# A change to a kernel

A Trainium2 kernel in raw Bass. Each change is traced through the code before it is run; then its result is given, and at the end why.

## The inputs

From the reference program:

~~~python
D_MODEL = 1024
BATCH = 1
SEQ = 128
DEPTH = 2
DEC_BATCH = 1
DEC_SEQ = 256
PAST_LEN = 128
GRID_W = 64
POS_BASE = 10000.0
N_MIXERS = 2
N_LAYERS_A = (DEPTH + 1) // 2
N_LAYERS_B = DEPTH // 2
N_DIR = 2
CHUNK = 64
HA = 8
DKA = 128
DVA = 128
CONV_K = 3
HB = 8
DKB = 128
DVB = 128
N_EXPERTS = 16
N_GROUPS = 4
EXP_PER_GROUP = N_EXPERTS // N_GROUPS
TOP_K = 2
D_FF = 512
EPS = 1e-6
PA = 2 * HA * DKA + 2 * HA * DVA + 2 * N_DIR * HA
CONV_CH = 2 * HA * DKA + HA * DVA
PB = 2 * HB * DKB + 2 * HB * DVB + 2 * N_DIR * HB
kernel_name = "bidir_gdn_mlstm_prefix_diffusion_step"
~~~

The reference program's inputs, by name, type and shape:

~~~text
x_prompt: float32 [1, 128, 1024]
x_sample: float32 [1, 256, 1024]
state_gdn_S: float32 [1, 1, 2, 8, 128, 128]
state_mlstm_C: float32 [1, 1, 2, 8, 128, 128]
state_mlstm_n: float32 [1, 1, 2, 8, 128]
state_mlstm_m: float32 [1, 1, 2, 8]
c: float32 [1, 1024]
c_ctx: float32 [1024]
ada_w: float32 [2, 1024, 6144]
ada_b: float32 [2, 6144]
norm1_g: float32 [2, 1024]
norm2_g: float32 [2, 1024]
gdn_w_in: float32 [1, 1024, 4128]
gdn_conv_w: float32 [1, 3, 3072]
gdn_a_log: float32 [1, 2, 8]
gdn_dt_bias: float32 [1, 2, 8]
gdn_norm_g: float32 [1, 128]
gdn_w_out: float32 [1, 1024, 1024]
mlstm_w_in: float32 [1, 1024, 4128]
mlstm_gate_b: float32 [1, 2, 2, 8]
mlstm_norm_g: float32 [1, 128]
mlstm_w_out: float32 [1, 1024, 1024]
router_w: float32 [1024, 16]
router_bias: float32 [16]
exp_w_gate: float32 [2, 16, 1024, 512]
exp_w_up: float32 [2, 16, 1024, 512]
exp_w_down: float32 [2, 16, 512, 1024]
final_norm_g: float32 [1024]
~~~

## The kernel

This version passes the check below. Parts that the changes do not touch are left out, as marked.

~~~python
from contextlib import ExitStack
import concourse.bass as bass
import numpy as np
from concourse import mybir
F32 = mybir.dt.float32
I32 = mybir.dt.int32
U32 = mybir.dt.uint32
ALU = mybir.AluOpType
ACT = mybir.ActivationFunctionType
AX_X = mybir.AxisListType.X
P = 128
D = 1024
KD = D // P
T_PROMPT = 128
T_SAMPLE = 256
T = T_PROMPT + T_SAMPLE
NT = T // P
DEPTH = 2
H = 8
N_DIR = 2
NU = N_DIR * NT
CHUNK = 64
NC = T // CHUNK
E = 16
# ... lines 25 to 33 left out
SLOT = 4096
# ... lines 35 to 52 left out
def constants():
# ... lines 54 to 58 left out
    for d in range(N_DIR):
        before = (j <= i) if d == 0 else (j >= i)
# ... lines 61 to 91 left out
class Chain:
    def __init__(self, eng, sem, base=0, turn=None, per=0):
        self.eng, self.sem, self.base, self.turn, self.per, self.n = eng, sem, base, turn, per, 0
    def value(self):
        return self.base + self.n + (0 if self.turn is None else self.turn * self.per)
    def __call__(self, ins):
        ins.then_inc(self.sem, 1)
        self.n += 1
        self.eng.wait_ge(self.sem, self.value())
# ... lines 101 to 105 left out
def program(nc, a):
    with ExitStack() as ctx:
        def sb(name, shape, dt=F32):
            return ctx.enter_context(nc.sbuf_tensor(name, shape, dt))
        def sem(name):
            return ctx.enter_context(nc.semaphore(name))
        def dram(name, shape, dt=F32):
            return nc.dram_tensor(name, shape, dt, kind="Internal").ap()
        bank = ctx.enter_context(nc.psum_tensor("bank", [P, 8, 512], F32))
        slot = sb("slot", [P, 6, SLOT])
        const = sb("const", [P, C_ALL])
        xT = sb("xT", [P, KD, T])
        hnT = sb("hnT", [P, KD, T])
# ... lines 119 to 129 left out
        router = sb("router", [P, KD, E])
# ... lines 131 to 133 left out
        hcol = sb("hcol", [P, 4, NU])
# ... lines 135 to 137 left out
        def take(n, where=None):
            lo = at[0]
            at[0] += n
            assert at[0] <= SCR, at[0]
            return scr[:, lo:lo + n]
# ... lines 143 to 153 left out
        vb = take(NU * P)
        kbe = take(NU * P)
        kend = take(NU * P)
# ... lines 157 to 176 left out
        hn_d = [dram(f"hn_d{i}", [T, D]) for i in range(DEPTH)]
# ... lines 178 to 214 left out
        def ada_product(out, w):
            w = w.rearrange("p (k n) -> p k n", k=KD)
            for k in range(KD):
                mm = nc.tensor.matmul(out, cond[:, k, :], w[:, k, :], start=(k == 0), stop=(k == KD - 1))
            return mm
        def ada_products_pe(pe, g):
            for i in range(GROUP):
                b = g * GROUP + i
                pe.wait_ge(ada_in[ADA_SLOT[b]], 32 if b >= 6 else 16)
                ada_product(bank[0:2, 4 + i, :], slot[:, ADA_SLOT[b], :]).then_inc(ada_used, 1)
# ... lines 225 to 231 left out
        def ada_group_dve(dve, g):
# ... lines 233 to 237 left out
            nc.vector.tensor_tensor(mod_blocks[:, bs], bank[:, 3, 0:GROUP * 8].rearrange("p (b j c) -> p b j c", b=GROUP, j=4),
                                    ada_b_blocks[:, bs].unsqueeze(3).to_broadcast([P, GROUP, 4, 2]),
                                    ALU.add).then_inc(mod_ready, 1)
# ... lines 241 to 246 left out
        def block_norm_act(act, n, after):
# ... lines 248 to 251 left out
            nc.scalar.activation(rs[:, 1, :], bank[:, 0, 0:T], ACT.Ln, bias=eps_col,
                                 scale=1.0 / D).then_inc(rs_ready, 1)
            act.wait_ge(rs_ready, 2 * n + 1)
            nc.scalar.activation(rs[:, 0, :], rs[:, 1, :], ACT.Exp, scale=-0.5).then_inc(rs_ready, 1)
# ... lines 256 to 267 left out
        def block_norm_dve(dve, n):
            dve.wait_ge(rs_ready, 2 * n + 2)
            for k in range(KD):
                for g, lo, hi in SPANS:
                    g_col = gain[:, n, k, g:g + 1] if n < 2 * DEPTH else norm_g[:, n, k:k + 1]
# ... lines 273 to 275 left out
        def residual_dve(dve, n):
            layer, sub = n // 2, n % 2
            for c in range(KD):
                dve.wait_ge(delta_mm, n * KD + c + 1)
                for g, lo, hi in SPANS:
                    nc.vector.scalar_tensor_tensor(
                        out=xT[:, c, lo:hi], in0=bank[:, c, lo:hi], scalar=mod[:, layer, 3 * sub + 2, c, g:g + 1],
                        in1=xT[:, c, lo:hi], op0=ALU.mult, op1=ALU.add).then_inc(moved, 1)
# ... lines 284 to 315 left out
        def gdn_gates_act(act):
# ... lines 317 to 319 left out
            nc.scalar.activation(W[1], W[1], ACT.Exp, scale=-1.0).then_inc(gate_act, 1)
            act.wait_ge(gate_act, 2)
            nc.scalar.activation(W[2], W[1], ACT.Ln, bias=ones[0:R, 0:1]).then_inc(gate_act, 1)
            nc.scalar.activation(row_bias[:, 4:5], row_bias[:, 0:1], ACT.Exp).then_inc(gate_act, 1)
            nc.scalar.activation(W[3], bank[0:R, 1, 0:T], ACT.Exp, scale=-1.0).then_inc(gate_act, 1)
            act.wait_ge(gate_dve, 2)
            nc.scalar.activation(W[10], W[7], ACT.Exp).then_inc(gate_act, 1)
            nc.scalar.activation(W[11], W[9], ACT.Exp).then_inc(gate_act, 1)
# ... lines 328 to 330 left out
        def gdn_gates_dve(dve, step):
            dve.wait_ge(gate_mm, 1)
            nc.vector.tensor_scalar(W[0], bank[0:R, 0, 0:T], row_bias[:, 1:2], None, ALU.add).then_inc(gate_dve, 1)
# ... lines 334 to 347 left out
        def mlstm_gates_act(act):
# ... lines 349 to 351 left out
            nc.scalar.activation(W[2], W[2], ACT.Exp, scale=-1.0).then_inc(gate_act, 1)
# ... lines 353 to 355 left out
            nc.scalar.activation(W[15], W[12], ACT.Exp).then_inc(gate_act, 1)
            nc.scalar.activation(W[16], W[13], ACT.Exp, scale=-1.0).then_inc(gate_act, 1)
            nc.scalar.activation(W[17], W[14], ACT.Exp).then_inc(gate_act, 1)
# ... lines 359 to 362 left out
        def mlstm_gates_dve(dve, step):
            dve.wait_ge(gate_mm, 2)
            step(nc.vector.tensor_scalar(W[0], bank[0:R, 0, 0:T], row_bias[:, 2:3], None, ALU.add))
            nc.vector.tensor_scalar(W[1], bank[0:R, 1, 0:T], row_bias[:, 3:4], None, ALU.add).then_inc(gate_dve, 1)
# ... lines 367 to 415 left out
        g_col = sem("g_col")
# ... lines 417 to 423 left out
        g_tr = sem("g_tr")
        g_kk = sem("g_kk")
        g_tok = sem("g_tok")
        g_inv = sem("g_inv")
# ... lines 428 to 439 left out
        g_ada_in = [sem(f"g_ada_in{i}") for i in range(2)]
        g_ada = sem("g_ada")
# ... lines 442 to 445 left out
        CHAIN_BANK = (0, 1, 6, 7)
# ... lines 447 to 463 left out
        def gdn_pe(pe):
            with pe.Fori(0, H) as h:
                pe.wait_ge(g_w, h * 16 + 16)
                for s in range(4):
                    if s == 2:
                        pe.wait_ge(g_y, h * 2 + 2)
                    for k in range(KD):
                        mm = nc.tensor.matmul(bank[:, s, 0:T], slot[:, 0, (k * 4 + s) * P:(k * 4 + s + 1) * P],
                                              hnT[:, k, :], start=(k == 0), stop=(k == KD - 1))
# ... lines 473 to 475 left out
                    nc.tensor.matmul(bank[:, s, 0:T], ones, square[:, s, :], start=True, stop=True).then_inc(g_ss, 1)
                pe.wait_ge(g_silu, h * 4 + 4)
# ... lines 478 to 489 stand in the diff
                    mm = nc.tensor.matmul(bank[:, 6 + u // NT, t * P:(t + 1) * P], knT[:, t * P:(t + 1) * P],
                                          kbT[:, u * P:(u + 1) * P], start=True, stop=True)
# ... lines 492 to 494 left out
                                          qnT[:, t * P:(t + 1) * P], start=True, stop=True)
                mm.then_inc(g_kk, 1)
                pe.wait_ge(g_ada_in[1], h * 16 + 16)
                ada_product(bank[32:34, 3, :], slot[:, 3, :]).then_inc(g_ada, 1)
                pe.wait_ge(g_tok, h + 1)
                for g in range(N_DIR):
                    pe.wait_ge(g_inv, h * 14 + g + 1)
                    for t in range(NT):
                        u = g * NT + t
                        mm = nc.tensor.transpose(bank[:, 4 + g, t * P:(t + 1) * P], DT[:, u * P:(u + 1) * P], ident)
                    mm.then_inc(g_ips, 1)
                for lev in range(1, LEVELS):
                    pe.wait_ge(g_lev, h * 5 + lev)
                    for g in range(N_DIR):
                        pe.wait_ge(g_inv, h * 14 + 2 * lev + g + 1)
                        for t in range(NT):
                            us = slice((g * NT + t) * P, (g * NT + t + 1) * P)
# ... lines 512 to 514 left out
                    for g in range(N_DIR):
                        pe.wait_ge(g_x, h * 10 + 2 * (lev - 1) + g + 1)
                        for t in range(NT):
                            us = slice((g * NT + t) * P, (g * NT + t + 1) * P)
# ... lines 519 to 531 left out
                for g in range(N_DIR):
                    pe.wait_ge(g_inv, h * 14 + 12 + g + 1)
                    for t in range(NT):
                        us = slice((g * NT + t) * P, (g * NT + t + 1) * P)
# ... lines 536 to 588 left out
        def gdn_act(act):
            with act.Fori(0, H) as h:
                for s in range(3):
                    act.wait_ge(g_proj, h * 4 + s + 1)
                    nc.scalar.activation(qkv[:, s, :], bank[:, s, 0:T], ACT.Identity,
                                         scale=conv_w[:, bass.ds(h, 1), 1, s]).then_inc(g_mid, 1)
# ... lines 595 to 602 left out
                for s in range(2):
# ... lines 604 to 606 left out
                    nc.scalar.activation(rs[:, s, :], rs[:, s, :], ACT.Exp, scale=-0.5).then_inc(g_rs, 1)
                act.wait_ge(cols_ready, 1)
                nc.scalar.activation(hcol[:, :, :].rearrange("p q (d t) -> p q t d", d=N_DIR),
                                     cols[:, :, :, :].rearrange("p q t (d h) -> p q t d h", h=H)[:, :, :, :, bass.ds(h, 1)]
                                     .rearrange("p q t d h -> p q t (d h)"), ACT.Copy).then_inc(g_col, 1)
                act.wait_ge(g_rows, h * 32 + 32)
                nc.scalar.activation(dirs(decay_b), rows_b[:, 0, :, :], ACT.Exp).then_inc(g_col, 1)
                act.wait_ge(g_arg, h * 2 + 2)
                nc.scalar.activation(EM, EM, ACT.Exp).then_inc(g_exp, 1)
                for g in range(N_DIR):
                    act.wait_ge(g_ips, h * 22 + g + 1)
                    nc.scalar.activation(Dm[:, g * T:(g + 1) * T], bank[:, 4 + g, 0:T], ACT.Copy).then_inc(g_inv, 1)
                for lev in range(1, LEVELS):
# ... lines 620 to 622 left out
                    if lev in (1, 2):
                        i = lev - 1
                        act.wait_ge(g_ada, h * 2 + 2)
                        nc.scalar.activation(ada_rows[:, i, :], bank[32 * i:32 * i + 2, 3, :], ACT.Copy).then_inc(g_ada_sb, 1)
                for g in range(N_DIR):
                    act.wait_ge(g_wps, h * 2 + g + 1)
                    nc.scalar.activation(nwT[:, g * T:(g + 1) * T], bank[:, 4 + g, 0:T], ACT.Copy,
                                         scale=-1.0).then_inc(g_w2, 1)
# ... lines 631 to 640 left out
                nc.scalar.activation(rs[:, 0, :], bank[:, 3, 0:T], ACT.Ln, bias=eps_col,
                                     scale=1.0 / P).then_inc(g_ors, 1)
                act.wait_ge(g_ors, h * 3 + 2)
                nc.scalar.activation(rs[:, 0, :], rs[:, 0, :], ACT.Exp, scale=-0.5).then_inc(g_ors, 1)
        def gdn_dve(dve):
            with dve.Fori(0, H) as h:
                step = Chain(dve, g_dve, turn=h, per=GDN_DVE)
                for s in range(3):
                    dve.wait_ge(g_mid, h * 3 + s + 1)
                    def tap(lo, hi, shift, w):
                        return nc.vector.scalar_tensor_tensor(
                            out=qkv[:, s, lo:hi], in0=bank[:, s, lo + shift:hi + shift],
                            scalar=conv_w[:, bass.ds(h, 1), w, s], in1=qkv[:, s, lo:hi],
                            op0=ALU.mult, op1=ALU.add)
# ... lines 655 to 659 left out
                nc.vector.scalar_tensor_tensor(out=qnT, in0=qkv[:, 0, :], scalar=float(P) ** -0.5, in1=rs[:, 0, :],
                                               op0=ALU.mult, op1=ALU.mult).then_inc(g_qk, 1)
                dve.wait_ge(g_rs, h * 4 + 4)
                nc.vector.tensor_tensor(knT, qkv[:, 1, :], rs[:, 1, :], ALU.mult).then_inc(g_qk, 1)
                dve.wait_ge(g_qk, h * 2 + 2)
# ... lines 665 to 670 stand in the diff
                dve.wait_ge(g_lt, h + 1)
                step(nc.vector.tensor_tensor(
                    DT.rearrange("p (d t i) -> p d t i", d=N_DIR, t=NT),
                    LT.rearrange("p (d t i) -> p d t i", d=N_DIR, t=NT),
                    level_mask(0).to_broadcast([P, N_DIR, NT, P]), ALU.mult))
                for g in range(N_DIR):
                    v3 = DT[:, g * T:(g + 1) * T].rearrange("p (t i) -> p t i", t=NT)
# ... lines 678 to 694 stand in the diff
                for lev in range(1, LEVELS):
                    for g in range(N_DIR):
                        gs = slice(g * T, (g + 1) * T)
# ... lines 698 to 700 left out
                        nc.vector.tensor_tensor(DT[:, gs], DT[:, gs], bank[:, 6 + g, 0:T],
                                                ALU.subtract).then_inc(g_inv, 1)
                dve.wait_ge(g_ada_tr, h + 1)
                bs = bass.ds(h * 2 + 2 * GROUP, 2)
                nc.vector.tensor_tensor(mod_blocks[:, bs], bank[:, 3, 0:16].rearrange("p (b j c) -> p b j c", b=2, j=4),
                                        ada_b_blocks[:, bs].unsqueeze(3).to_broadcast([P, 2, 4, 2]),
                                        ALU.add).then_inc(g_mod, 1)
                for ch, j, _, s in STEPS:
                    if s is None:
# ... lines 710 to 715 left out
                    src = bank[:, CHAIN_BANK[ch], P:2 * P]
                    old = state_of(ch, j)
                    if old is None:
                        nc.vector.tensor_copy(new, src).then_inc(g_ssb, 1)
                    else:
# ... lines 721 to 724 left out
                        nc.vector.scalar_tensor_tensor(out=new, in0=old, scalar=decay_b[:, end:end + 1], in1=src,
                                                       op0=ALU.mult, op1=ALU.add).then_inc(g_ssb, 1)
# ... lines 727 to 736 left out
        def gdn_pool(pool):
            with pool.Fori(0, H) as h:
                pool.wait_ge(g_col, h * 2 + 2)
                em4 = EM.rearrange("p (d t i) -> p d t i", d=N_DIR, t=NT)
                nc.gpsimd.tensor_tensor(em4, rows_b[:, 0, :, :].rearrange("p d (t i) -> p d t i", t=NT),
                                        hcol[:, 0, :].rearrange("p (d t o) -> p d t o", d=N_DIR, o=1)
                                        .to_broadcast([P, N_DIR, NT, P]), ALU.subtract).then_inc(g_arg, 1)
# ... lines 744 to 746 left out
                nc.gpsimd.tensor_tensor(em4, em4, incl.rearrange("p d (o i) -> p d o i", o=1)
                                        .to_broadcast([P, N_DIR, NT, P]), ALU.mult).then_inc(g_em, 1)
                pool.wait_ge(g_lt, h + 1)
                for lev in range(1, LEVELS):
                    nc.gpsimd.tensor_tensor(
                        levT[:, lev - 1, :].rearrange("p (d t i) -> p d t i", d=N_DIR, t=NT),
                        LT.rearrange("p (d t i) -> p d t i", d=N_DIR, t=NT),
                        level_mask(lev).to_broadcast([P, N_DIR, NT, P]), ALU.mult).then_inc(g_lev, 1)
                nc.gpsimd.tensor_tensor(dirs(qdT), qnT.unsqueeze(1).to_broadcast([P, N_DIR, T]), dirs(decay_b),
                                        ALU.mult).then_inc(g_qd, 1)
        def gdn_sync(sp):
            def weights(h):
                sp.dma_start(slot[:, 0, :], a["gdn_w"][bass.ds(h, 1), :, :].rearrange("a p n -> p (a n)")).then_inc(g_w, 16)
            def modulations(b, i):
                sp.dma_start(slot[:, 2 + i, :], a["ada_w"][bass.ds(b, 1)].rearrange("a p n -> (a p) n"))\
                    .then_inc(g_ada_in[i], 16)
            def rows_and_states(h):
                for q in range(2):
                    src = rows_d[0, q].rearrange("(d h) t -> h d t", d=N_DIR)[bass.ds(h, 1), :, :]
                    sp.dma_start(rows_b[:, q, :, :], src.to_broadcast([P, N_DIR, T])).then_inc(g_rows, 16)
                src = a["gdn_S"].rearrange("(d h) k v -> h k d v", d=N_DIR)[bass.ds(h, 1)]
                sp.dma_start(Ss[:, :, 0, :], src.rearrange("a k d v -> (a k) d v")).then_inc(g_state, 16)
            def store(h):
                wait_turn(sp, g_ssb, h * 10 + 10, rows_out, 32)
                dst = a["o_S"].rearrange("(d h) k v -> h k d v", d=N_DIR)[bass.ds(h, 1)]
                sp.dma_start(dst.rearrange("a k d v -> (a k) d v"), Sp[:, :, 1, :]).then_inc(g_stored, 16)
# ... lines 773 to 777 left out
            with sp.Fori(0, H - 1) as h:
                wait_turn(sp, g_proj, h * 4 + 4, rows_out, 32)
                weights(h + 1)
                for i in range(2):
                    wait_turn(sp, g_ada, h * 2 + 1 + i, rows_out, 32)
# ... lines 783 to 788 left out
            sp.wait_ge(g_ada, 2 * H)
            wout_sync(sp, 0)
            store(H - 1)
        def wout_sync(sp, layer):
            sp.dma_start(slot[:, 2:4, :], a["w_out"][layer].rearrange("p (s n) -> p s n", s=2)).then_inc(wout_in, 16)
# ... lines 794 to 805 left out
        m_ev = sem("m_ev")
# ... lines 807 to 810 left out
        m_arg = sem("m_arg")
        m_exp = sem("m_exp")
# ... lines 813 to 825 left out
        m_dve = sem("m_dve")
# ... lines 827 to 831 left out
        mqT = take(T)
        mkT = take(T)
        mvT = take(T)
        og = take(T)
        v_aug = take(NT * VA).rearrange("p (t e) -> p t e", t=NT)
        mEM = take(NU * P)
# ... lines 838 to 849 left out
                return Cs[:, d, j, :]
            return None if j == 0 else Cp[:, d, j - 1, :]
# ... lines 852 to 864 stand in the diff
                    for t in range(NT):
                        mm = nc.tensor.transpose(bank[:, b, t * P:(t + 1) * P], src[:, t * P:(t + 1) * P], ident)
                    mm.then_inc(m_tr, 1)
                for t in range(NT):
                    mm = nc.tensor.matmul(bank[:, 6, t * P:(t + 1) * P], mkT[:, t * P:(t + 1) * P],
                                          mqT[:, t * P:(t + 1) * P], start=True, stop=True)
# ... lines 871 to 874 left out
                pe.wait_ge(m_ev, h * 4 + 4)
                for ch, j, s in MCH:
                    if s is None:
# ... lines 878 to 885 left out
            def outputs(h):
# ... lines 887 to 889 left out
                for d in range(N_DIR):
# ... lines 891 to 896 left out
                    for ch, j, _ in MCH:
                        _, dd, cs = CHAINS[ch]
                        C = cell_of(ch, j)
                        if dd != d or C is None:
# ... lines 901 to 905 left out
                        mm = nc.tensor.matmul(bank[:, 6 + d, lo:lo + CHUNK], C[:, P:P + 1].to_broadcast([P, P]), q,
                                              start=False, stop=False, skip_group_check=True)
                mm.then_inc(m_nd, 1)
            def squares_sum(h):
                pe.wait_ge(m_sq, h + 1)
                nc.tensor.matmul(bank[:, 7, 0:T], ones, msq, start=True, stop=True).then_inc(m_ss, 1)
            project(0)
# ... lines 913 to 943 stand in the diff
                act.wait_ge(m_h, h + 1)
                nc.scalar.activation(msq, hs, ACT.Square).then_inc(m_sq, 1)
            def root(h):
                act.wait_ge(m_ss, h + 1)
                nc.scalar.activation(rs[:, 0, :], bank[:, 7, 0:T], ACT.Ln, bias=eps_col,
# ... lines 949 to 972 stand in the diff
                    kw.rearrange("p (d t i) -> p d t i", d=N_DIR, t=NT),
                    bank[:, 4, 0:T].rearrange("p (o t i) -> p o t i", o=1, t=NT).to_broadcast([P, N_DIR, NT, P]),
                    hcol[:, 1, :].rearrange("p (d t o) -> p d t o", d=N_DIR, o=1).to_broadcast([P, N_DIR, NT, P]),
                    ALU.mult).then_inc(m_kw, 1)
                dve.wait_ge(m_state, h * 16 + 16)
                if before is not None:
                    dve.wait_ge(m_stored, before * 16 + 16)
                for ch, j, s in MCH:
                    if s is None:
# ... lines 982 to 988 left out
                    src = bank[:, ch, 0:A1]
                    if old is None:
                        nc.vector.tensor_copy(new, src).then_inc(m_ssb, 1)
                    else:
                        if j > 0:
                            dve.wait_ge(m_ssb, h * 10 + STATE_AT[(ch, j - 1)] + 1)
                        nc.vector.scalar_tensor_tensor(out=new, in0=old[:, 0:A1], scalar=mrows[:, 1, d, end:end + 1],
                                                       in1=src, op0=ALU.mult, op1=ALU.add).then_inc(m_ssb, 1)
                dve.wait_ge(m_em, h + 1)
# ... lines 998 to 1003 stand in the diff
                step(nc.vector.tensor_tensor(dirs(den), dirs(den), mrows[:, 2, :, :], ALU.max))
                step(nc.vector.reciprocal(den, den))
                step(nc.vector.tensor_tensor(dirs(hd), bank[:, 4:6, 0:T], dirs(den), ALU.mult))
                nc.vector.tensor_tensor(hs, hd[:, 0:T], hd[:, T:2 * T], ALU.add).then_inc(m_h, 1)
# ... lines 1008 to 1012 left out
                nc.vector.tensor_tensor(yT[:, bass.ds(h, 1), :].rearrange("p a t -> p (a t)"), hd[:, 0:T], og,
# ... lines 1014 to 1020 left out
        def mlstm_pool(pool):
            with pool.Fori(0, H) as h:
                em4 = mEM.rearrange("p (d t i) -> p d t i", d=N_DIR, t=NT)
                pool.wait_ge(m_col, h + 1)
                pool.wait_ge(m_rows, h * 48 + 48)
                nc.gpsimd.tensor_tensor(em4, hcol[:, 0, :].rearrange("p (d t o) -> p d t o", d=N_DIR, o=1)
                                        .to_broadcast([P, N_DIR, NT, P]),
                                        mrows[:, 0, :, :].rearrange("p d (t i) -> p d t i", t=NT),
                                        ALU.subtract).then_inc(m_arg, 1)
                wait_turn(pool, m_arg, h * 2 + 1, const_in, 16 * CONST_DMAS)
                nc.gpsimd.tensor_scalar(mEM, mEM, 0.0, None, ALU.min).then_inc(m_arg, 1)
                pool.wait_ge(m_exp, h + 1)
                nc.gpsimd.tensor_tensor(em4, em4, incl.rearrange("p d (o i) -> p d o i", o=1)
                                        .to_broadcast([P, N_DIR, NT, P]), ALU.mult).then_inc(m_em, 1)
                pool.wait_ge(m_ev, h * 4 + 1)
                nc.gpsimd.tensor_tensor(dirs(mqd), mqT.unsqueeze(1).to_broadcast([P, N_DIR, T]), mrows[:, 1, :, :],
                                        ALU.mult).then_inc(m_qd, 1)
        def mlstm_sync(sp):
            def weights(h):
                sp.dma_start(slot[:, 0, :], a["mlstm_w"][bass.ds(h, 1), :, :].rearrange("a p n -> p (a n)")).then_inc(m_w, 16)
            def rows_and_states(h):
                for q in range(3):
                    src = rows_d[1, q].rearrange("(d h) t -> h d t", d=N_DIR)[bass.ds(h, 1), :, :]
                    sp.dma_start(mrows[:, q, :, :], src.to_broadcast([P, N_DIR, T])).then_inc(m_rows, 16)
                src = a["mlstm_C"].rearrange("(d h) k v -> h k d v", d=N_DIR)[bass.ds(h, 1)]
                sp.dma_start(Cs[:, :, 0, 0:A1], src.rearrange("a k d v -> (a k) d v")).then_inc(m_state, 16)
            def store(h):
                wait_turn(sp, m_ssb, h * 10 + 10, rows_out, 80)
                dst = a["o_C"].rearrange("(d h) k v -> h k d v", d=N_DIR)[bass.ds(h, 1)]
                sp.dma_start(dst.rearrange("a k d v -> (a k) d v"), Cp[:, :, 1, 0:A1]).then_inc(m_stored, 16)
# ... lines 1051 to 1053 left out
            with sp.Fori(0, H - 1) as h:
                wait_turn(sp, m_proj, h * 4 + 4, rows_out, 80)
                weights(h + 1)
                store(h)
                wait_turn(sp, m_h, h + 1, rows_out, 80)
# ... lines 1059 to 1065 stand in the diff
        hid = take(FF)
        hidT = take(FF)
        ysb = take(D)
        NE3 = NT * E
        rt = [take(NE3) for _ in range(9)]
# ... lines 1071 to 1074 left out
        r16 = [take(E) for _ in range(3)]
        more_f = take(MAX_MORE * E)
# ... lines 1077 to 1083 left out
        n_more = sb("n_more", [1, 1], I32)
        pass_f = sb("pass_f", [P, N_PASSES])
        pass_expert = sb("pass_expert", [1, N_PASSES], I32)
# ... lines 1087 to 1093 stand in the diff
        e_count = sem("e_count")
        e_pos = sem("e_pos")
        e_place = sem("e_place")
# ... lines 1097 to 1109 left out
        w_gate = [slot[:, 0, :].rearrange("p (k f) -> p k f", k=KD), slot[:, 5, :].rearrange("p (k f) -> p k f", k=KD)]
        w_up = [slot[:, 1, :].rearrange("p (k f) -> p k f", k=KD), slot[:, 2, :].rearrange("p (k f) -> p k f", k=KD)]
        w_down = [slot[:, 4, :].rearrange("p (k n) -> p k n", k=KF), slot[:, 3, :].rearrange("p (k n) -> p k n", k=KF)]
        def passes(eng, layer):
            eng.wait_ge(e_place, 2 * layer + 2)
            more = eng.value_load(n_more[0:1, 0:1], min_val=0, max_val=MAX_MORE - 1)
            return eng.snap(more + more % 2 + E)
# ... lines 1117 to 1134 stand in the diff
            for t in range(NT):
                for tt in range(t):
                    nc.tensor.matmul(bank[:, 6, t * E:(t + 1) * E], ones, cnt[:, tt, :], start=(tt == 0), stop=False)
                nc.tensor.matmul(bank[:, 6, t * E:(t + 1) * E], before, cnt[:, t, :], start=(t == 0), stop=True)
            for t in range(NT):
                mm = nc.tensor.matmul(bank[:, 6, NT * E:(NT + 1) * E], ones, cnt[:, t, :], start=(t == 0),
# ... lines 1141 to 1144 left out
            for k in range(2):
                mm = nc.tensor.transpose(bank[:, 7, k * N_PASSES:(k + 1) * N_PASSES], lv[:, k, :],
# ... lines 1147 to 1161 stand in the diff
            def tg(x):
                return x.rearrange("p (t g) -> p t g", t=NT)
            def each(x, n=E):
                return x.unsqueeze(2).to_broadcast([P, NT, n])
            def row(c, n=E):
                return const[:, c:c + n].unsqueeze(1).to_broadcast([P, NT, n])
            TT = nc.vector.tensor_tensor
            RED = nc.vector.tensor_reduce
            dve.wait_ge(e_logit, layer + 1)
            step(RED(r1[0], te(bank[:, 7, 0:NE3]), AX_X, ALU.max))
            TT(te(rt[0]), te(bank[:, 7, 0:NE3]), each(r1[0]), ALU.subtract).then_inc(e_shift, 1)
            dve.wait_ge(e_prob, layer + 1)
            step(RED(r1[1], te(rt[0]), AX_X, ALU.add))
            step(nc.vector.reciprocal(r1[1], r1[1]))
            step(TT(te(rt[1]), te(rt[0]), each(r1[1]), ALU.mult))
            step(TT(te(rt[2]), te(rt[1]), router_b[:, :].unsqueeze(1).to_broadcast([P, NT, E]), ALU.add))
            v = rt[2].rearrange("p (n i) -> p n i", i=PER_GROUP)
# ... lines 1179 to 1186 left out
            step(TT(r4[4], r4[4], r4[6], ALU.add))
# ... lines 1188 to 1207 left out
            TT(rt[6], rt[4], rt[5], ALU.add).then_inc(e_count, 1)
# ... lines 1209 to 1215 left out
            for m in range(2, NT):
                step(nc.vector.scalar_tensor_tensor(out=r16[0], in0=count, scalar=float(m * P + 1), in1=r16[0],
                                                    op0=ALU.is_ge, op1=ALU.add))
            step(nc.vector.tensor_tensor_scan(r16[1], ones[:, 0:E], r16[0], 0.0, ALU.mult, ALU.add))
            m3 = more_f.rearrange("p (q e) -> p q e", q=MAX_MORE)
            step(TT(m3, r16[1].unsqueeze(1).to_broadcast([P, MAX_MORE, E]),
                    const[:, C_MORE:C_MORE + MAX_MORE].unsqueeze(2).to_broadcast([P, MAX_MORE, E]), ALU.is_le))
            step(RED(pass_f[:, E:N_PASSES], m3, AX_X, ALU.add))
            step(nc.vector.tensor_scalar(pass_f[:, E:N_PASSES], pass_f[:, E:N_PASSES], float(E - 1), None, ALU.min))
            step(nc.vector.tensor_copy(pass_f[:, 0:E], const[:, C_INDEX16:C_INDEX16 + E]))
            step(nc.vector.tensor_copy(pass_expert[:, :], pass_f[0:1, :]))
            step(TT(r16[2], r16[1], r16[0], ALU.subtract))
            step(TT(r16[2], r16[2], const[:, C_INDEX16:C_INDEX16 + E], ALU.subtract))
            step(nc.vector.tensor_scalar(r16[2], r16[2], float(E - 1), float(P), ALU.add, ALU.mult))
            for k in range(TOP_K):
                step(TT(rt[7], bank[:, 6, 0:NE3], rt[4 + k], ALU.mult))
                step(RED(r1[6], te(rt[7]), AX_X, ALU.add))
                step(TT(te(rt[7]), te(rt[4 + k]), row(C_INDEX16), ALU.mult))
                step(RED(r1[7], te(rt[7]), AX_X, ALU.add))
                step(TT(te(rt[7]), te(rt[4 + k]), r16[2].unsqueeze(1).to_broadcast([P, NT, E]), ALU.mult))
                step(RED(r1[2], te(rt[7]), AX_X, ALU.add))
                out = place_f[:, k * NT:(k + 1) * NT]
                step(nc.vector.scalar_tensor_tensor(out=out, in0=r1[7], scalar=float(P), in1=r1[6],
                                                    op0=ALU.mult, op1=ALU.add))
                step(nc.vector.scalar_tensor_tensor(out=r1[2], in0=r1[6], scalar=float(P), in1=r1[2],
                                                    op0=ALU.is_ge, op1=ALU.mult))
                step(TT(out, out, r1[2], ALU.add))
            nc.vector.tensor_copy(place[:, :], place_f).then_inc(e_place, 1)
            nc.vector.tensor_copy(n_more[0:1, 0:1], r16[1][0:1, E - 1:E]).then_inc(e_place, 1)
            dve.wait_ge(e_lt, layer + 1)
            nc.vector.tensor_copy(expl[:, :, 0:N_PASSES], bank[:, 7, 0:2 * N_PASSES].rearrange("p (k n) -> p k n", k=2))\
                .then_inc(e_expl, 1)
# ... lines 1248 to 1254 stand in the diff
        def moe_pe(pe, layer, n):
            e = moe[layer]
# ... lines 1257 to 1359 left out
        def moe_start_pool(pool, layer):
# ... lines 1361 to 1365 left out
                    nc.gpsimd.indirect_dma_start(list_d[layer], bass.IndirectOffsetOnAxis(ap=place[:, i:i + 1], axis=0),
                                                 lsrc[:, k, t, :], None).then_inc(e_listed[layer], 16)
# ... lines 1368 to 1375 stand in the diff
                nc.gpsimd.tensor_copy(gidx[:, par:par + 1], expl[:, 0, bass.ds(p, 1)]).then_inc(e["idx"], 1)
                wait_turn(pool, e["idx"], idx_count, e_expl, layer + 1)
                nc.gpsimd.indirect_dma_start(XG[:, par, :], None, hn_d[layer],
# ... lines 1379 to 1401 left out
        def moe_weights(sp, layer):
            e = moe[layer]
            def expert(p):
                x = sp.value_load(pass_expert[0:1, bass.ds(p, 1)], min_val=0, max_val=E - 1)
# ... lines 1406 to 1419 left out
        def moe_sync(sp, layer, n):
# ... lines 1421 to 1442 left out
            src = out_d[layer].rearrange("(k t p) n -> p k t n", k=2, t=NT)
            for k in range(2):
                sp.dma_start(yk[:, k], src[:, k]).then_inc(e_yk, 16)
        def combine_dve(dve, layer, step):
            dve.wait_ge(e_yk, 32 * (layer + 1))
            for t in range(NT):
                step(nc.vector.tensor_scalar(yk[:, 0, t, :], yk[:, 0, t, :], g_tok_k[0][:, t:t + 1], None, ALU.mult))
                nc.vector.scalar_tensor_tensor(out=yk[:, 0, t, :], in0=yk[:, 1, t, :], scalar=g_tok_k[1][:, t:t + 1],
                                               in1=yk[:, 0, t, :], op0=ALU.mult, op1=ALU.add).then_inc(e_comb, 1)
# ... lines 1452 to 1464 left out
        def _(sp):
            for i in range(6):
                sp.dma_start(slot[:, i, :], a["ada_w"][i]).then_inc(ada_in[i], 16)
                if i == 0:
                    for name, dst in LOADS:
                        sp.dma_start(dst, a[name]).then_inc(const_in, 16)
                    sp.dma_start(router_b[:, :], a["router_b"].to_broadcast([P, E])).then_inc(const_in, 16)
                    sp.dma_start(m_fin[:, 1:2], a["mlstm_m"]).then_inc(const_in, 16)
            sp.wait_ge(ada_used, 1)
            sp.dma_start(slot[:, 0, :], a["gdn_w"][0]).then_inc(g_w, 16)
            for b in (6, 7):
                sp.wait_ge(ada_used, ADA_SLOT[b] + 1)
                sp.dma_start(slot[:, ADA_SLOT[b], :], a["ada_w"][b]).then_inc(ada_in[ADA_SLOT[b]], 16)
# ... lines 1478 to 1503 left out
            sp.dma_start(a["o_y"], hnT[:, :, :]).then_inc(stored, 16)
# ... lines 1505 to 1560 left out
        def _(dve):
# ... lines 1562 to 1564 left out
            nc.vector.tensor_tensor(xT[:, :, T_PROMPT:T], xT[:, :, T_PROMPT:T], hnT[:, :, 0:T_SAMPLE],
                                    ALU.add).then_inc(moved, 1)
# ... lines 1567 to 1598 left out
        def _(pool):
            nc.gpsimd.memset(far_f[:, :], float(FAR)).then_inc(far_out, 1)
# ... lines 1601 to 1662 left out
~~~

## The check

Each version is built for the chip and then run in the instruction-level simulator with its race detector on. The run must end, and the outputs must be finite and agree with the reference within bounds. A version can fail by a data race, a semaphore race, a deadlock, NaN or inf, wrong values, a read of memory that it has not written, or a refusal by the build. The simulator fills memory that was never written with NaN and refuses most reads of bytes that still belong to an earlier tile. The race detector takes semaphore waits and drains, with what follows from them, as order. Queue order serves between TensorE's matmuls and transposes, except in the row-tile case below; on another engine it does not order a compute instruction's write after an earlier compute instruction's read, whatever the distance. It also counts as data races, when nothing orders them, two engines on one PSUM bank and 32-partition quadrant, reads included; two matmuls from different row tiles of one tiling mode into one bank and quadrant; and two Pool instructions in which different Q7 cores both read or both write the same 16 partitions, the cores being counted from each operand's start partition. A wait on an engine's compute instruction covers its earlier compute instructions. Most reads of SBUF or PSUM bytes last written under another tensor's name are refused, padding included.

## Change 1, to the kernel above

~~~diff
--- before.py
+++ after.py
@@ -478,12 +478,12 @@
                 for t in range(NT):
                     mm = nc.tensor.transpose(bank[:, 4, t * P:(t + 1) * P], qkv[:, 2, t * P:(t + 1) * P], ident)
                 mm.then_inc(g_tr, 1)
+                pe.wait_ge(g_ada_in[0], h * 16 + 16)
+                ada_product(bank[0:2, 3, :], slot[:, 2, :]).then_inc(g_ada, 1)
                 pe.wait_ge(g_qk, h * 2 + 2)
                 for t in range(NT):
                     mm = nc.tensor.transpose(bank[:, 5, t * P:(t + 1) * P], knT[:, t * P:(t + 1) * P], ident)
                 mm.then_inc(g_tr, 1)
-                pe.wait_ge(g_ada_in[0], h * 16 + 16)
-                ada_product(bank[0:2, 3, :], slot[:, 2, :]).then_inc(g_ada, 1)
                 pe.wait_ge(g_kb, h + 1)
                 for u in range(NU):
                     t = u % NT
@@ -665,6 +665,17 @@
                 dve.wait_ge(g_rows, h * 32 + 32)
                 nc.vector.tensor_tensor(dirs(kbT), knT.unsqueeze(1).to_broadcast([P, N_DIR, T]), rows_b[:, 1, :, :],
                                         ALU.mult).then_inc(g_kb, 1)
+                dve.wait_ge(g_col, h * 2 + 2)
+                dve.wait_ge(g_tr, h * 2 + 2)
+                def by_column(out, b, q):
+                    src = bank[:, b, 0:T].rearrange("p (o t i) -> p o t i", o=1, t=NT)
+                    return nc.vector.tensor_tensor(
+                        out.rearrange("p (d t i) -> p d t i", d=N_DIR, t=NT), src.to_broadcast([P, N_DIR, NT, P]),
+                        hcol[:, q, :].rearrange("p (d t o) -> p d t o", d=N_DIR, o=1).to_broadcast([P, N_DIR, NT, P]),
+                        ALU.mult)
+                by_column(vb, 4, 1)
+                by_column(kbe, 5, 2)
+                by_column(kend, 5, 3).then_inc(g_tok, 1)
                 dve.wait_ge(g_em, h + 1)
                 dve.wait_ge(g_kk, h * 2 + 1)
                 nc.vector.tensor_tensor(dirs(LT), bank[:, 6:8, 0:T], dirs(EM), ALU.mult).then_inc(g_lt, 1)
@@ -678,17 +689,6 @@
                     nc.vector.scalar_tensor_tensor(out=v3, in0=v3, scalar=-1.0,
                                                    in1=ident.unsqueeze(1).to_broadcast([P, NT, P]),
                                                    op0=ALU.mult, op1=ALU.add).then_inc(g_inv, 1)
-                dve.wait_ge(g_col, h * 2 + 2)
-                dve.wait_ge(g_tr, h * 2 + 2)
-                def by_column(out, b, q):
-                    src = bank[:, b, 0:T].rearrange("p (o t i) -> p o t i", o=1, t=NT)
-                    return nc.vector.tensor_tensor(
-                        out.rearrange("p (d t i) -> p d t i", d=N_DIR, t=NT), src.to_broadcast([P, N_DIR, NT, P]),
-                        hcol[:, q, :].rearrange("p (d t o) -> p d t o", d=N_DIR, o=1).to_broadcast([P, N_DIR, NT, P]),
-                        ALU.mult)
-                by_column(vb, 4, 1)
-                by_column(kbe, 5, 2)
-                by_column(kend, 5, 3).then_inc(g_tok, 1)
                 dve.wait_ge(g_kk, h * 2 + 2)
                 nc.vector.tensor_tensor(dirs(AT), bank[:, 2, 0:T].unsqueeze(1).to_broadcast([P, N_DIR, T]), dirs(EM),
                                         ALU.mult).then_inc(g_at, 1)
@@ -852,13 +852,15 @@
         MCH = [(ch, j, s) for ch, j, _, s in STEPS]
         MLSTM_DVE = 5
         def mlstm_pe(pe):
-            def project(h):
+            def project(h, before=None):
                 pe.wait_ge(m_w, h * 16 + 16)
                 for s in range(4):
                     for k in range(KD):
                         mm = nc.tensor.matmul(bank[:, s, 0:T], slot[:, 0, (k * 4 + s) * P:(k * 4 + s + 1) * P],
                                               hnT[:, k, :], start=(k == 0), stop=(k == KD - 1))
                     mm.then_inc(m_proj, 1)
+                    if s == 2 and before is not None:
+                        squares_sum(before)
             def states(h):
                 pe.wait_ge(m_ev, h * 4 + 3)
                 for b, src in ((4, mkT), (5, mvT)):
@@ -913,31 +915,32 @@
             states(0)
             with pe.Fori(0, H - 1) as h:
                 outputs(h)
-                project(h + 1)
-                squares_sum(h)
+                project(h + 1, h)
                 states(h + 1)
                 pe.wait_ge(m_rs, h * 2 + 1)
             outputs(H - 1)
             squares_sum(H - 1)
             pe.wait_ge(m_y, 2 * H)
         def mlstm_act(act):
-            def projected(h):
-                for s, dst, scale in ((0, mqT, float(P) ** -0.5), (1, mkT, 1.0), (2, mvT, 1.0)):
+            def projected(h, parts):
+                for s, dst, scale in ((0, mqT, float(P) ** -0.5), (1, mkT, 1.0), (2, mvT, 1.0))[parts]:
                     act.wait_ge(m_proj, h * 4 + s + 1)
                     nc.scalar.activation(dst, bank[:, s, 0:T], ACT.Copy, scale=scale).then_inc(m_ev, 1)
             def output_gate(h):
                 act.wait_ge(m_proj, h * 4 + 4)
                 nc.scalar.activation(og, bank[:, 3, 0:T], ACT.Exp, scale=-1.0).then_inc(m_ev, 1)
-            def decays(h):
+            def columns(h):
                 act.wait_ge(cols_ready, 2)
                 nc.scalar.activation(hcol[:, 0:2, :].rearrange("p q (d t) -> p q t d", d=N_DIR),
                                      cols[:, 0:2, :, :].rearrange("p q t (d h) -> p q t d h", h=H)[:, :, :, :, bass.ds(h, 1)]
                                      .rearrange("p q t d h -> p q t (d h)"), ACT.Copy).then_inc(m_col, 1)
+            def decays(h):
+                act.wait_ge(m_arg, h * 2 + 2)
+                nc.scalar.activation(mEM, mEM, ACT.Exp).then_inc(m_exp, 1)
+            def values(h):
                 act.wait_ge(m_tr, h * 2 + 2)
                 nc.scalar.activation(v_aug[:, :, 0:P], bank[:, 5, 0:T].rearrange("p (t e) -> p t e", t=NT),
                                      ACT.Copy).then_inc(m_v, 1)
-                act.wait_ge(m_arg, h * 2 + 2)
-                nc.scalar.activation(mEM, mEM, ACT.Exp).then_inc(m_exp, 1)
             def outputs(h):
                 act.wait_ge(m_nd, h + 1)
                 nc.scalar.activation(dirs(den), bank[:, 6:8, 0:T], ACT.Abs).then_inc(m_abs, 1)
@@ -949,24 +952,26 @@
                                      scale=1.0 / P).then_inc(m_rs, 1)
                 act.wait_ge(m_rs, h * 2 + 1)
                 nc.scalar.activation(rs[:, 0, :], rs[:, 0, :], ACT.Exp, scale=-0.5).then_inc(m_rs, 1)
-            projected(0)
+            columns(0)
+            projected(0, slice(0, 3))
             output_gate(0)
+            values(0)
             decays(0)
             with act.Fori(0, H - 1) as h:
                 outputs(h)
-                projected(h + 1)
+                projected(h + 1, slice(0, 1))
+                columns(h + 1)
+                projected(h + 1, slice(1, 2))
                 root(h)
+                projected(h + 1, slice(2, 3))
                 act.wait_ge(m_y, h * 2 + 2)
                 output_gate(h + 1)
+                values(h + 1)
                 decays(h + 1)
             outputs(H - 1)
             root(H - 1)
         def mlstm_dve(dve):
             def states(h, before=None):
-                step = Chain(dve, m_dve, turn=h, per=MLSTM_DVE)
-                dve.wait_ge(m_ev, h * 4 + 4)
-                step(nc.vector.tensor_scalar(og, og, 1.0, None, ALU.add))
-                step(nc.vector.reciprocal(og, og))
                 dve.wait_ge(m_col, h + 1)
                 dve.wait_ge(m_tr, h * 2 + 2)
                 nc.vector.tensor_tensor(
@@ -998,6 +1003,10 @@
                 dve.wait_ge(m_qk, h + 1)
                 nc.vector.tensor_tensor(dirs(PT), bank[:, 6, 0:T].unsqueeze(1).to_broadcast([P, N_DIR, T]), dirs(mEM),
                                         ALU.mult).then_inc(m_pt, 1)
+                dve.wait_ge(m_ev, h * 4 + 4)
+                step = Chain(dve, m_dve, turn=h, per=MLSTM_DVE)
+                step(nc.vector.tensor_scalar(og, og, 1.0, None, ALU.add))
+                step(nc.vector.reciprocal(og, og))
             def outputs(h):
                 step = Chain(dve, m_dve, base=2, turn=h, per=MLSTM_DVE)
                 dve.wait_ge(m_abs, h + 1)
@@ -1059,7 +1068,7 @@
                 rows_and_states(h + 1)
             store(H - 1)
         at[0] = 0
-        htok = take(2 * D).rearrange("p (s n) -> p s n", s=2)
+        htok = take(NT * D).rearrange("p (s n) -> p s n", s=NT)
         XG = take(2 * D).rearrange("p (s n) -> p s n", s=2)
         xgT = take(D)
         sl = take(FF)
@@ -1087,7 +1096,7 @@
         yk = slot[:, 0:2, :].rearrange("p s n -> p (s n)")[:, 0:2 * NT * D].rearrange("p (k t n) -> p k t n", k=2, t=NT)
         e_tr = sem("e_tr")
         e_tok = sem("e_tok")
-        e_hn_out = [sem(f"e_hn_out{i}") for i in range(NT)]
+        e_hn_out = sem("e_hn_out")
         e_logit = sem("e_logit")
         e_shift = sem("e_shift")
         e_prob = sem("e_prob")
@@ -1117,18 +1126,17 @@
         def route_pe(pe, layer):
             pe.wait_ge(hn_ready, 2 * KD * (2 * layer + 2))
             for t in range(NT):
+                for k in range(KD):
+                    mm = nc.tensor.matmul(bank[:, 7, t * E:(t + 1) * E], hnT[:, k, t * P:(t + 1) * P],
+                                          router[:, k, :], start=(k == 0), stop=(k == KD - 1))
+            mm.then_inc(e_logit, 1)
+            for t in range(NT):
                 if t == 2:
                     pe.wait_ge(e_tok, 6 * layer + 2)
                 for k in range(KD):
                     mm = nc.tensor.transpose(bank[:, 2 * (t % 2) + k // 4, (k % 4) * P:(k % 4 + 1) * P],
                                              hnT[:, k, t * P:(t + 1) * P], ident)
                 mm.then_inc(e_tr, 1)
-                if t == 1:
-                    for tt in range(NT):
-                        for k in range(KD):
-                            mm = nc.tensor.matmul(bank[:, 7, tt * E:(tt + 1) * E], hnT[:, k, tt * P:(tt + 1) * P],
-                                                  router[:, k, :], start=(k == 0), stop=(k == KD - 1))
-                    mm.then_inc(e_logit, 1)
             pe.wait_ge(e_count, layer + 1)
             cnt = rt[6].rearrange("p (t e) -> p t e", t=NT)
             before = const[:, C_BEFORE:C_BEFORE + P]
@@ -1147,15 +1155,13 @@
                                          ident[0:N_PASSES, 0:N_PASSES])
             mm.then_inc(e_lt, 1)
         def route_act(act, layer):
+            act.wait_ge(e_shift, layer + 1)
+            nc.scalar.activation(rt[0], rt[0], ACT.Exp).then_inc(e_prob, 1)
             for t in range(NT):
                 act.wait_ge(e_tr, 3 * layer + t + 1)
-                if t == 2:
-                    act.wait_ge(e_hn_out[0], 16 * (layer + 1))
                 for b in range(2):
-                    nc.scalar.activation(htok[:, t % 2, b * 512:(b + 1) * 512], bank[:, 2 * (t % 2) + b, :],
+                    nc.scalar.activation(htok[:, t, b * 512:(b + 1) * 512], bank[:, 2 * (t % 2) + b, :],
                                          ACT.Copy).then_inc(e_tok, 1)
-            act.wait_ge(e_shift, layer + 1)
-            nc.scalar.activation(rt[0], rt[0], ACT.Exp).then_inc(e_prob, 1)
         def route_dve(dve, layer, step):
             def te(x):
                 return x.rearrange("p (t e) -> p t e", t=NT)
@@ -1248,7 +1254,7 @@
         def route_sync(sp, layer):
             for t in range(NT):
                 sp.wait_ge(e_tok, 6 * layer + 2 * t + 2)
-                sp.dma_start(hn_d[layer][t * P:(t + 1) * P, :], htok[:, t % 2, :]).then_inc(e_hn_out[t], 16)
+                sp.dma_start(hn_d[layer][t * P:(t + 1) * P, :], htok[:, t, :]).then_inc(e_hn_out, 16)
         def lists_sync(sp, layer):
             sp.wait_ge(e_listed[layer], 16 * 2 * NT)
             sp.dma_start(lists[0:N_PASSES, :], list_d[layer].rearrange("(n p) k -> n (p k)", p=P)).then_inc(e_list_in, 16)
@@ -1368,8 +1374,7 @@
             nc.gpsimd.memset(XG[:, :, :], 0.0).then_inc(xg_clear, 1)
             pool.wait_ge(xg_clear, layer + 1)
             pool.wait_ge(e_expl, layer + 1)
-            for t in range(NT):
-                pool.wait_ge(e_hn_out[t], 16 * (layer + 1))
+            pool.wait_ge(e_hn_out, 16 * NT * (layer + 1))
         def moe_pool(pool, layer, n):
             e = moe[layer]
             def gather(p, par, idx_count):
~~~

### Trace

1. Hunks in order.
 - gdn_pe: the first `ada_product` (bank 3, partitions 0:2, slot 2, `g_ada_in[0]`, `g_ada`) moves ahead of the knT transposes into bank 5.
 - gdn_dve: the `g_col`/`g_tr` waits and three `by_column` calls (banks 4, 5; `vb`, `kbe`, `kend`; `g_tok`) move ahead of `LT`, `DT` and the two `g_inv` instructions.
 - mlstm_pe: `squares_sum(before)` (bank 7, `m_sq`, `m_ss`) goes inside `project`, after s=2.
 - mlstm_act: `projected` is split, `columns`/`values`/`decays` are separated, `root` is interleaved (`m_col`, `m_v`, `m_exp`, `hcol`, `v_aug`).
 - mlstm_dve: the two `og` steps move to the end of `states`.
 - MoE: `htok` has NT=3 parts instead of 2, `e_hn_out` is one semaphore, the router logits come first, and the Exp precedes the `htok` copies.

2. Ada product. Is bank 3 free? `pe.wait_ge(g_silu, h * 4 + 4)` stands before the transposes and counts four parts, the bank 3 projection among them. How silu reads bank 3 is in lines left out. The readers of turn h-1 were already behind the projection into bank 3, which is not moved. For slot 2, h=0 wants 16 and h=7 wants 128; the reload for h+1 waits for `g_ada` at h*2+1, which this same product supplies. `g_ada` still reaches h*2+1, then h*2+2. No wait here depends on a later PE instruction.

3. by_column, data side. `dve.wait_ge(g_tr, h * 2 + 2)` is met by the last knT transpose, so all earlier PE work is finished, including the previous turn's reads of `vb`, `kbe` and `kend`. `hcol` is written under `g_col` h*2+2. PE rewrites banks 4 and 5 only after `pe.wait_ge(g_tok, h + 1)`, which the third call meets, covering the two before it. ACT's `g_col` needs nothing from the DVE instructions now behind. The data of this move holds.

4. by_column, what `g_tok` used to cover. In the old order `g_tok` stood after both `scalar_tensor_tensor ... .then_inc(g_inv, 1)`. A PE that passed `g_tok` at h+1 therefore knew that both DVE increments of `g_inv` had arrived. In the new order `g_tok` precedes `LT`, `DT` and both of those increments. Does something else now order them?

5. Who increments `g_inv`? Per turn, DVE adds 2 (g=0, g=1), ACT adds 2 by `nc.scalar.activation(Dm[...], bank[:, 4 + g, 0:T], ACT.Copy).then_inc(g_inv, 1)`, and DVE adds 10 in the levels: 14, matching `h * 14`. PE's lines are `pe.wait_ge(g_inv, h * 14 + g + 1)`, three transposes of `DT`, then `mm.then_inc(g_ips, 1)`. ACT's are `act.wait_ge(g_ips, h * 22 + g + 1)`, then the copy.

6. Turn h=0 by hand. PE passes `g_tok` >= 1 while DVE is still at `LT`.
 - DVE g=0 finishes: `g_inv` = 1.
 - PE's wait for 1 passes; it transposes `DT` columns 0:384 into bank 4; `g_ips` = 1.
 - ACT's wait for 1 passes; it copies bank 4 to `Dm`; `g_inv` gains 1.
 - PE's second wait asks for 2.

 The 2 can be DVE g=0 plus DVE g=1, or DVE g=0 plus ACT g=0. DVE g=1 is issued right after g=0, but nothing in the ACT path waits for it: ACT hangs on `g_ips`, which hangs on `g_inv` = 1 alone.

7. Can an earlier wait close it? `g_lt` and `g_lev` lie before the g=0 instruction or belong to Pool. The g=1 increment has no wait before it other than the `DT` step. DVE's next waits, `g_kk` at h*2+2 and later, come after it. The memory page says the Vector queue is strict FIFO, which orders g=1 after g=0, not before an ACT instruction started by g=0. A middle turn (h=3: waits 43 and 44, ACT's increment able to be the 44th) and the last (h=7: 99 and 100) behave alike.

8. What follows from it: the wait for h*14+2 can be met by different increments. Were ACT's to come first, PE would read `DT` columns 384:768 while the g=1 instruction writes them. In simulated time DVE g=1 probably ends well before three transposes and an ACT copy, so values and NaN are not the likely sign; the unordered increment is.

9. mLSTM. Order on PE is project s=0..2, `squares_sum`, s=3, states. ACT does q, columns, k, `root(h)` (needs `m_ss`, issued after s=2), v, then `m_y`. `m_sq` for h is issued in ACT's `outputs(h)` before all of that, so there is no cycle. Bank 7 was read by the Abs before `m_h`, and `m_sq` follows `m_h`. `columns(h+1)` overwrites `hcol`: the DVE reader `kw` is behind `m_h`, the Pool reader behind the earlier `m_arg` wait in `decays`.

10. The `og` steps. The chain still counts 2 in `states` and then base 2 with 3 in `outputs`, 5 per turn. `m_ev` per turn stays q, k, v, og, so `h * 4 + 3` is v and `h * 4 + 4` is the gate. PE's transposes into banks 4 and 5 wait for v, whose ACT copy follows `m_h`, so the DVE read of `bank[:, 4:6]` is over.

11. Router. `e_logit` is given before the transposes; DVE answers with `e_shift`, ACT does Exp, then the copies; PE at t=2 waits for `e_tok` 6*layer+2, which ACT reaches after `e_tr` for t=0. No cycle. `htok` now has a part per t, so dropping the `e_hn_out[0]` wait leaves no reuse within a layer. The merged semaphore is waited only at 48 per layer, the full sum of three DMAs; the DMA page warns about partial totals, and none is used. The scratch grows by 1024 floats; SCR is left out.

12. Weighing. Every place but one closes. The forecast is that the detector reports the `g_inv` wait for h*14+2, where DVE's g=1 increment and ACT's g=0 increment are unordered after `g_tok` moved ahead; this is met in the first turn. A data race on `DT` is the same fault seen from memory and ranks second.

Verdict before the run: it fails with a semaphore race (chance of passing: 6 in 100).

### Result

The version failed with a semaphore race.

~~~text
SemaphoreRace: Activation (I-2537) increments semaphore 151:g_inv from 2 to 3 and is not ordered after PE (I-958)'s wait for it >= 2, which can be met by DVE (I-3233) (incremented it to 2) and also by this update: on hardware the wait may pass after either.
~~~

## Trying a fix

Steps 4 to 6 found this: at `h` = 0, PE I-958's `g_inv` >= 2 may count ACT I-2537 instead of DVE I-3233 (1 to 2). One wait for `h * 14 + 2` before the transposes requires both DVE increments before ACT can start, keeping the early `by_column` calls.

~~~diff
--- before.py
+++ after.py
@@ -498,6 +498,6 @@
                 ada_product(bank[32:34, 3, :], slot[:, 3, :]).then_inc(g_ada, 1)
                 pe.wait_ge(g_tok, h + 1)
+                pe.wait_ge(g_inv, h * 14 + 2)
                 for g in range(N_DIR):
-                    pe.wait_ge(g_inv, h * 14 + g + 1)
                     for t in range(NT):
                         u = g * NT + t
~~~

Before PE's first `g_ips` increment, ACT cannot add to `g_inv`, so the hoisted wait counts exactly two DVE increments and covers both halves of `DT`. DVE reaches them without needing those transposes, so no cycle appears, and the total stays 14. The remaining risk is a second fault that this one hid, in the mLSTM reordering or the router's left-out lines; the printed waits there close. Chance of passing: 86 in 100.

The patched version passed the check.

The run confirms that the hoisted wait clears the report and that no hidden fault shows; it was not run on a chip. This cures the fault: ACT's increments of the turn now follow the wait through `g_ips`. Given up is the overlap of PE's g=0 transposes with DVE's g=1 instruction, an overlap the original `g_tok` order also excluded. The printed code shows no second place to mend. The other hunks passed together; no run tested one alone.

## Why change 1 failed

By the check's rule, an increment that a wait did not count, and that could meet it in place of a counted one, must be ordered after the wait or after the increments that it counted; ACT's was neither. Before the change, `g_tok` protected the lines.

On a chip the wait could pass early and PE read `DT` columns 384:768 before g=1 has written them; the simulated run had DVE first, so that harm is possible, likely rare, not run.

The trace in hindsight. The forecast was right. Steps 4 to 6 decided it, and they hold. Step 7's "no wait before it other than the `DT` step" is too narrow: DVE's waits on `g_em`, on `g_kk` at h*2+1 and on `g_lt` also stand before g=1, but all stand before g=0 too and order nothing against ACT. The result bears out step 8's guess that DVE's g=1 comes first in simulated time. The second sign named, a race on `DT`, is the same fault, and the patched version shows none. The bank 3 silu reads in step 2 and SCR in step 11 rested on left-out lines; the patched version keeps both places, which clears them for the check only.

To carry over. When an increment is moved earlier on its queue, list the other increments it used to stand behind; where a second engine also raises one of those semaphores, check that each wait on it can still be met by only one set of increments: any that it does not count, and that could meet it in place of a counted one, must be ordered after the wait or after those that it counts.
